# A change to a kernel

A Trainium2 kernel in raw Bass. Each change is traced through the code before it is run; then its result is given, and at the end why.

## The inputs

From the reference program:

~~~python
D_MODEL = 1024
BATCH = 1
SEQ = 256
DEPTH = 1
SSD_INNER = 2 * D_MODEL
SSD_HEAD_DIM = 64
SSD_HEADS = SSD_INNER // SSD_HEAD_DIM
SSD_GROUPS = 8
SSD_HEADS_PER_GROUP = SSD_HEADS // SSD_GROUPS
SSD_STATE = 128
SSD_CONV = 4
SSD_CHUNK = 128
SSD_CONV_DIM = SSD_INNER + 2 * SSD_GROUPS * SSD_STATE
SC_WIDTH = D_MODEL
SC_KERNEL = 3
N_EXPERTS = 64
TOP_K = 8
N_EXPERT_GROUPS = 8
TOPK_EXPERT_GROUPS = 4
D_EXPERT = 256
ROUTED_SCALE = 2.5
MOE_BLOCK = 128
LN_EPS = 1e-5
RMS_EPS = 1e-5
ALPHA = (2.0 * DEPTH) ** 0.25
BETA = (8.0 * DEPTH) ** -0.25
_IN_SIZES = (SSD_INNER, SSD_CONV_DIM, SSD_HEADS, SC_WIDTH, SC_WIDTH, SC_WIDTH, D_MODEL, D_MODEL)
IN_COLS = int(sum(_IN_SIZES))
IN_SPLITS = [int(v) for v in np.cumsum(_IN_SIZES)[:-1]]
DEPTH_2 = 2
HEAD_DIM = 64
FOX_HEADS = 8
FOX_WIDTH = FOX_HEADS * HEAD_DIM
POOL_GROUPS = 4
POOL_WINDOWS = (2, 4, 8, 16)
POOL_WIDTH = D_MODEL - FOX_WIDTH
POOL_GROUP_DIM = POOL_WIDTH // POOL_GROUPS
Q_BLOCK = 128
DECAY_LORA = 64
def setup_inputs(seed=0):
    out = dict(first_inputs(seed))
    for name, value in second_inputs(seed + 1).items():
        if name != "x":
            out[name + "_2"] = value
    return out
def setup_inputs(seed=0):
    import zlib
    import numpy as np
    out = dict(_drawn_inputs(seed))
    spreads = {}
    factors = {'ssd_conv_b': 8.0,
     'ssd_D': 7.569,
     'ssd_norm_w': 2.861,
     'hy_q_gain_2': 4.024,
     'hy_k_gain_2': 4.089,
     'rw_k_k_2': 6.462,
     'rw_ln_b_2': 6.932}
    for name, (base, spread) in spreads.items():
        noise = np.random.default_rng([zlib.crc32(name.encode()), seed]).standard_normal(out[name].shape)
        drawn = base * np.exp(spread * noise) if base else spread * noise
        out[name] = __import__('jax').numpy.asarray(drawn.astype(out[name].dtype))
    for name, factor in factors.items():
        out[name] = (out[name] * factor).astype(out[name].dtype)
    return out
~~~

## The kernel

This version passes the check below. Parts that the changes do not touch are left out, as marked.

~~~python
from contextlib import ExitStack
import numpy as np
import concourse.bass as bass
from concourse import mybir
from concourse.alu_op_type import AluOpType as ALU
ACT = mybir.ActivationFunctionType
F32 = mybir.dt.float32
F32R = mybir.dt.float32r
BF16 = mybir.dt.bfloat16
I32 = mybir.dt.int32
AX = mybir.AxisListType.X
P = 128
T = 256
D = 1024
ALPHA = 2.0 ** 0.25
TILE = 128
SLOT = 16 * TILE
RING = 7
NARROW = 4
RING_KB = 10
HI_KB = RING_KB + 8 * RING
HIS = 3
AREA = HI_KB + 8 * HIS
N_EXPERTS = 64
FIXED = 6
MORE = (68, 76, 84, 92, 8, 48)
# ... lines 27 to 31 left out
        self.flag, self.limit, self.after, self.items, self.adds = flag, limit, after, [], 0
class Queue:
# ... lines 34 to 37 left out
        self.flags = None
    def into(self):
        return self.open[-1].items if self.open else self.items
    def do(self, after, emit):
        count = self.side if self.open else self.main
        for b in self.open:
            b.adds += 1
        count.count += 1
        self.into().append((tuple(flat(after)), emit, count, 1))
        return (count, count.count)
# ... lines 48 to 52 left out
        self.flags = (tuple(flat(after)), row)
        self.items.append(("flags",))
    def branch(self, flag, limit, after=()):
# ... lines 56 to 86 left out
    def act(self, after, out, in_, func=ACT.Copy, **kw):
        return self.do(after, lambda e: e.activation(out, in_, func, **kw))
    def tt(self, after, out, a, b, op):
        return self.do(after, lambda e: e.tensor_tensor(out, a, b, op=op))
    def ts(self, after, out, a, s1, op0, s2=None, op1=ALU.bypass, **kw):
        return self.do(after, lambda e: e.tensor_scalar(out, a, s1, s2, op0=op0, op1=op1, **kw))
    def stt(self, after, out, a, s, b, op0, op1):
        return self.do(after, lambda e: e.scalar_tensor_tensor(out, a, s, b, op0=op0, op1=op1))
    def copy(self, after, out, a):
        return self.do(after, lambda e: e.tensor_copy(out, a))
# ... lines 97 to 100 left out
    def mm(self, after, *calls):
        def emit(e):
            for out, lhsT, rhs, start, stop in calls:
                ins = e.matmul(out, lhsT, rhs, start=start, stop=stop, skip_group_check=True)
            return ins
        return self.do(after, emit)
# ... lines 107 to 121 left out
        self.t, self.free = t, []
# ... lines 123 to 126 left out
        self.index, self.key, self.tiles, self.split = index, key, tiles, split
        self.done = []
class Core:
# ... lines 130 to 150 left out
        return self.nc.alloc_sbuf_tensor_at(name, list(shape), dt, offset=self.base + int(kb * 1024))
    def load(self, out, in_, after=(), queue=None):
# ... lines 153 to 157 left out
        self.sp.append((list(flat(after)), lambda e: e.dma_start(out, in_).then_inc(load.sem, 16)))
# ... lines 159 to 184 left out
class Stream:
    def __init__(self, core, plan, wts, experts):
        self.core, self.experts = core, experts
# ... lines 188 to 192 left out
        at = [RING_KB + 8 * i for i in range(RING)] + [AREA + k for k in MORE] + [HI_KB + 8 * i for i in range(HIS)]
        self.raw = [core.buf(f"wraw{i}", kb, [P, SLOT]) for i, kb in enumerate(at)]
        self.lo = [core.buf(f"wlo{i}", kb, [P, SLOT], F32R) for i, kb in enumerate(at[:RING])]
        self.hi = [core.buf(f"whi{i}", HI_KB + 8 * i, [P, SLOT], F32R) for i in range(HIS)]
        self.before = [()] * len(at)
        sems = [Count(f"ring{i}", core.sem(f"ring{i}")) for i in range(len(at))]
        user = [None] * len(at)
        hi_user = [None] * HIS
        at = turn = wide = nsplit = 0
# ... lines 202 to 243 left out
        _, place, part, group = s.key
# ... lines 245 to 260 left out
    def split(self, s, engine=None):
        core, last = self.core, s.hi_prev
        engine = engine or self.lo_engines[s.index % len(self.lo_engines)]
        s.lo = self.lo[s.place]
        a = core.act.act([s.landed, last.done if last else []], s.hi[:, 0:s.n], s.raw[:, 0:s.n])
        b = engine.tt([a], s.lo[:, 0:s.n], s.raw[:, 0:s.n], s.hi[:, 0:s.n].bitcast(F32), ALU.subtract)
        s.ready = [a, b]
    def take(self, key):
        s = self.slots[self.next]
        assert s.key == key, (s.key, key)
        self.next += 1
        self.issue(s.index + len(self.raw))
        self.look(s, self.lead - self.late)
        return s
# ... lines 275 to 280 left out
    def ahead(self, upto, engine=None, now=None):
# ... lines 282 to 291 left out
GROUPS_OF = {"f": [], "s": [], "p": [], "q": []}
for kind, size, number in (("f", 2, FIXED // 2), ("s", 1, SOLO), ("p", 2, (N_EXPERTS - FIXED - SOLO - 4 * QUAD) // 2), ("q", 4, QUAD)):
    first = sum(len(g) for gs in GROUPS_OF.values() for g in gs)
    GROUPS_OF[kind] = [tuple(range(p, p + size)) for p in range(first, first + size * number, size)]
FLAGS = [g for gs in GROUPS_OF.values() for g in gs]
KINDS = {kind: iter(gs) for kind, gs in GROUPS_OF.items()}
GROUPS = [next(KINDS[k]) for k in "fffqsqsqsqpqsqssqsqsppppppq"]
ROUNDS = {1: 2, 2: 4, 4: 3}
PARAMS = []
def param(name, n):
    at = sum(k for _, k in PARAMS)
# ... lines 303 to 305 left out
C_CONVW = param("ssd_conv_w", 128)
# ... lines 307 to 310 left out
C_LN1G = param("ln1_g", 8)
# ... lines 312 to 328 left out
C_KA = param("rw_k_a", 8)
C_RK = param("rw_r_k", 8)
NPAR = sum(k for _, k in PARAMS)
def plan():
    out = []
    def add(key, tiles, split=True):
        out.append((key, tiles, split))
    def pair(key, mat, m0, nk=8, split=True):
# ... lines 337 to 352 left out
    for what, mat, m0 in (("sc_b", "w_in", 6176), ("sc_out", "w_sc_out", 0), ("gb", "w_in", 10272)):
# ... lines 354 to 377 left out
        for half in range(2):
# ... lines 379 to 382 left out
    def across(key, mat, m0, split=True):
        for half in range(2):
            add((key, half), [(mat, P * k, m0 + P * m) for k in range(4 * half, 4 * half + 4) for m in range(4)], split)
    def ffn(n):
        for m in range(22):
            add(("gate_up", n, m), [(f"{w}{n}", P * k, P * m) for k in range(8) for w in ("ffn_gate", "ffn_up")])
        tiles = [(f"ffn_down{n}", P * k, P * m) for m in range(8) for k in range(22)]
# ... lines 390 to 401 left out
    for i, k0 in enumerate((4, 6, 0, 2)):
# ... lines 403 to 455 left out
def layer(S, keys, x, evac, banks, nk=8, steps=2, half=None):
    K = S.core
    hi, lo, ready = x
    mts = {}
    mine = {}
    for key in keys:
        tiles = list(enumerate(S.find(key).tiles))
        n = len(tiles) // 2
        mine[key] = tiles if half is None else tiles[n * half:n * (half + 1)]
        for _, (mat, _, m0) in mine[key]:
            mts.setdefault((mat, m0), len(mts))
    for key in keys:
        s = S.find(key) if half else S.take(key)
        nt = len(mine[key])
        for n, (t, (mat, k0, m0)) in enumerate(mine[key]):
            mt, k = mts[mat, m0], k0 // P
            pairno, odd = divmod(mt, 2)
            first, last = k == 0 and odd == 0, k == nk - 1
# ... lines 474 to 494 left out
    for _ in main:
        for _ in range(per):
# ... lines 497 to 502 left out
    for _ in gen:
        for _ in range(n - 1):
# ... lines 505 to 511 left out
        for _ in gen:
            pass
def halves(ap):
    return ap.rearrange("p (i t) -> p i t", i=2)
def split_x(K, xh, xl, k, x32, after, eng=None):
# ... lines 517 to 521 left out
        self.K, self.bank, self.eps = K, bank, eps
# ... lines 523 to 527 left out
        self.done = self.K.pe.mm([ready, b.free if first else []], *[
            (b[:, i:i + 1], tile[:, P * i:P * (i + 1)], self.K.c["mean"][:, 0:1], first and i == 0, last) for i in range(2)])
# ... lines 530 to 534 left out
        K, b = self.K, self.bank
        t = K.act.act([self.done, self.early], self.cols, b[:, 0:2], ACT.Sqrt, bias=K.par[:, C_EPS + self.eps:C_EPS + self.eps + 1])
        b.free = [t]
        return K.dve.recip([t], self.cols, self.cols)
    def row(self, t):
        K, b = self.K, self.bank
        t = K.pe.mm([t, b.free], *[(b[:, P * i:P * (i + 1)], self.cols[:, i:i + 1].to_broadcast([P, P]), K.c["ident"][:, :], i == 0, True) for i in range(2)])
        return b[:, 0:T], t
def layer_norm(K, src, ready, sq, bm, bv, sq_free, out, dst=None, mean=None, gain=None):
    dst = dst or src
    made = []
# ... lines 546 to 557 left out
        bm.free = [made]
    if gain:
        _, gmean, bg, tile, spare = gain
        a = K.dve.ts([t, gmean[1]], spare, bm[:, 0:T], gmean[0], ALU.mult)
        a = K.dve.stt([a, tg], tile, bg[:, 0:T], 1.0 / D, spare, ALU.mult, ALU.subtract)
        bm.free, bg.free = [made, a], [a]
# ... lines 564 to 573 left out
    bv.free = [late[7][1]]
# ... lines 575 to 577 left out
def modulation(K, S, i, share=False):
# ... lines 579 to 595 left out
        K.prod_free = [t]
# ... lines 597 to 600 left out
        K.mod_ready[j] = K.dve.stt([t, K.t_par], K.mod[:, j:j + 1], K.acc[:, j:j + 1], plus, K.par[:, C_BADA + j:C_BADA + j + 1], ALU.add, ALU.add)
def first_block(K, S):
    pe, act, dve, pool = K.pe, K.act, K.dve, K.pool
    B = K.banks
# ... lines 605 to 612 left out
    K.csil = csil = K.buf("csil", A + 64, [P, D])
# ... lines 614 to 624 left out
    K.scr = K.buf("scr", A + 115, [P, D], BF16)
# ... lines 626 to 629 left out
    K.prod = K.buf("prod", A + 96, [P, D])
    K.prod_free, K.prod_also = [], []
    t_x = K.load(xf[:, :, :], K.ins["xT"].rearrange("p (j t) -> p j t", t=T))
    setup(K)
    par, t_par, ident = K.par, K.t_par, K.c["ident"]
    K.t_csil = K.load(csil[:, :], K.ins["c"].to_broadcast([P, D]))
    S.issue(1)
    t_mask = K.load(mask[:, :], K.cst("mask"), queue=act)
    K.t_csil = act.act([K.t_csil], csil[:, :], csil[:, :], ACT.Silu)
# ... lines 639 to 641 left out
    made = [dve.tt([t], xf[:, j, :], xf[:, j, :], B[0][:, 0:T], ALU.subtract) for j in range(8)]
    mods = [modulation(K, S, j, True) for j in range(8)]
    S.lead = 1
# ... lines 645 to 655 left out
    for j in range(8):
# ... lines 657 to 667 left out
        tiles = [(B[m // 2][:, T * (m % 2):T * (m % 2 + 1)], slice(TILE * m, TILE * (m + 1))) for m in range(16)]
        for m, (o, w) in enumerate(tiles):
            first = j == 0 and m % 2 == 0
            pe.mm([s.ready[0], h_ready[j], made if m == 0 else t_r if m == 14 else []],
                  (o, s.hi[:, w], h_hi[:, j, :], first, False), (o, s.hi[:, w], h_lo[:, j, :], False, False))
        done = [pe.mm([s.ready], (o, s.lo[:, w], h_hi[:, j, :], False, j == 7)) for o, w in tiles]
# ... lines 674 to 676 left out
        B[i].free = [act.act([done[2 * i + 1], K.prod_free], ch[:, 2 * i:2 * i + 2, :], halves(B[i][:, :]))]
# ... lines 678 to 680 left out
        b.free = [dve.tt([done[9 + 2 * i], B[i].free], o, halves(b[:, :]), o, ALU.mult)]
# ... lines 682 to 688 left out
    def steps_dt():
# ... lines 690 to 707 left out
        t1 = dve.ts([t, ta], dA[:, :], d, K.small[0:32, 0:1], ALU.mult, -1.0, ALU.mult)
        t2 = dve.fill([t], z2, 0.0)
# ... lines 710 to 713 left out
        tt = pe.tr([t3, K.t_cst, b.free], ident,
                   *[(b[:, 32 * i:32 * (i + 1)], d[:, P * i:P * (i + 1)]) for i in range(2)],
                   *[(b[:, 64 + 32 * i:96 + 32 * i], Acs[:, P * i:P * (i + 1)]) for i in range(2)])
        t4 = dve.copy([tt], dtT[:, :, :], b[:, 0:64].rearrange("p (i h) -> p i h", i=2))
        t5 = dve.copy([tt], AcsT[:, :, :], b[:, 64:128].rearrange("p (i h) -> p i h", i=2))
        b.free = [t4, t5]
# ... lines 720 to 725 left out
        for made, o, t in late:
            made.append(act.act([t], o, o, ACT.Silu))
        late.clear()
    def conv(dst, tile0, made):
        def evac(pairno, bank, done):
            t, js = [], (2 * pairno, 2 * pairno + 1)
            src = [bank[:, T * i:T * (i + 1)] for i in range(2)]
            for i, j in enumerate(js):
                f = tile0 + j
                t.append(act.act([done, t_par], dst[:, j, :], src[i], ACT.Identity, bias=par[:, C_CONVB + f:C_CONVB + f + 1],
                                 scale=par[:, C_CONVW + 96 + f:C_CONVW + 97 + f]))
# ... lines 737 to 752 left out
    def ssd():
# ... lines 754 to 772 left out
        def decay(n):
# ... lines 774 to 777 left out
            for j in range(2):
                te.append(act.act([tr, E_free.get(n - 2)], E[:, r, j, 0:T], bank[:, T * j:T * (j + 1)], ACT.Relu, scale=-1.0,
                                  bias=AcsT[:, 0, h0 + j:h0 + j + 1]))
                te.append(act.act([tr, E_free.get(n - 2)], E[:, r, j, T:384], bank[:, T * j + P:T * (j + 1)], ACT.Relu,
                                  scale=-1.0, bias=AcsT[:, 1, h0 + j:h0 + j + 1]))
# ... lines 783 to 847 left out
        for _ in range(later):
# ... lines 849 to 870 left out
    def evac_gb(i):
        def evac(_, bank, done):
            q = i % 2
            t = act.act([done, gate_free[q]], gate[:, q, :, :], halves(bank[:, :]), ACT.Tanh, scale=0.5)
            t2 = pool.ts([t], gate[:, q, :, :], gate[:, q, :, :], 0.5, ALU.mult, 0.5, ALU.add)
            o = yb[:, 2 * i:2 * i + 2, :]
            t2 = pool.tt([t2, yb_made[2 * i]], o, o, gate[:, q, :, :], ALU.mult)
# ... lines 878 to 881 left out
    def evac_ga(i):
        def evac(_, bank, done):
            o = ga[:, 2 * i:2 * i + 2, :]
            t = act.act([done, yb_made], o, halves(bank[:, :]), ACT.Tanh, scale=0.5)
            t2 = pool.ts([t], o, o, 0.5, ALU.mult, 0.5, ALU.add)
# ... lines 887 to 897 left out
    K.prod, K.prod_also = K.buf("prod2", A + 44, [P, D]), y_made
# ... lines 899 to 904 left out
    def evac_z(g):
        def evac(_, bank, done):
            q, y = g % 2, xs[:, 2 * g:2 * g + 2, :]
            t = act.act([done, tz_free[q]], tz[:, q, :, :], halves(bank[:, :]), ACT.Silu)
            t2 = dve.tt([t, y_made], y, y, tz[:, q, :, :], ALU.mult)
            tz_free[q] = [t2]
            g_made.append(t2)
            sq_made[g] = act.act([t2, sq_free[q]], sqz[:, q, :, :], y, ACT.Square)
# ... lines 913 to 921 left out
    def roots(n):
        o, b = r8[:, 4 * n:4 * n + 4, :], ms[n]
        t = act.act([st["ms"], y_made], o, b[:, 0:8].rearrange("p (g i) -> p g i", i=2), ACT.Sqrt, scale=4.0, bias=par[:, C_EPS:C_EPS + 1])
        b.free = [t]
# ... lines 926 to 928 left out
    def norm_y(groups):
        def lo(f, i, a):
            yn_free[i] = [a, dve.tt([a], y_lo[:, f, :], yn[:, i, :], y_hi[:, f, :].bitcast(F32), ALU.subtract)]
            y_ready.append(yn_free[i])
        late = None
        for g in groups:
# ... lines 935 to 939 left out
            for i in range(2):
                f = 2 * g + i
                t = dve.stt([t_b, g_made[g], yn_free[i]], yn[:, i, :], xs[:, f, :], par[:, C_NORM + f:C_NORM + f + 1],
                            b[:, T * (g % 2):T * (g % 2 + 1)], ALU.mult, ALU.mult)
                made.append(t)
                if late:
                    lo(*late)
# ... lines 947 to 949 left out
        lo(*late)
# ... lines 951 to 983 left out
    x1 = K.buf("x1", A + 40, [P, 8, T])
# ... lines 985 to 989 left out
    t_xa = act.act([t_xa], xa[:, :, :], xa[:, :, :], ACT.Copy, scale=ALPHA)
    v_ready = []
    def evac_o(pairno, bank, done):
        for i in range(2):
            j = 2 * pairno + i
            v_ready.append(dve.stt([done, t_xa, K.mod_ready[16 + j]], v[:, j, :], bank[:, T * i:T * (i + 1)],
                                   K.mod[:, 16 + j:17 + j], xa[:, j, :], ALU.mult, ALU.add))
        return v_ready[-2:]
    gains, scale = par[:, C_LN1G:C_LN1G + 8], K.mod[:, 32:40]
# ... lines 999 to 1003 left out
    ln_mean, ln_two = K.small[:, 16:18], K.small[:, 18:20]
    ln = dict(w_sq=w_sq, w_v=w_v, bs=bs, mean=ln_mean, two=ln_two)
    def prepare_mean():
        b = B[6]
        t = pe.mm([b.free], (b[:, 0:16], K.c["mean"][:, :], par[:, C_LN1G:C_LN1G + 16], True, True))
        b.free = st["ln"] = [dve.do([t], lambda e: e.tensor_reduce(ln_mean, b[:, 0:16].rearrange("p (n j) -> p n j", n=2), AX, ALU.add))]
        t = dve.ts([st["ln"]], b0[:, :], par[:, C_LN1B:C_LN1B + 8], ln_mean[:, 1:2], ALU.subtract)
        t1 = dve.tt([t], two8[:, 0, :], b0[:, :], b0[:, :], ALU.mult)
        t2 = dve.tt([t], two8[:, 1, :], b0[:, :], gains, ALU.mult)
        st["ln"] = [t1, t2, dve.fill([], w_sq[:, :, 0], 1.0 / D), dve.stt([], w_sq[:, :, 1], gains, 1.0 / D, gains, ALU.mult, ALU.mult),
                    dve.fill([], w_v[:, :, 0], 1.0 / D), dve.ts([], w_v[:, :, 1], gains, 1.0 / D, ALU.mult),
                    dve.ts([t2], w_v[:, :, 2], two8[:, 1, :], 1.0 / D, ALU.mult), dve.tt([t, K.mod_ready[32:40]], bs[:, :], b0[:, :], scale, ALU.mult)]
    def prepare_two():
        b = B[7]
        t = pe.mm([st["ln"], b.free], (b[:, 0:16], K.c["mean"][:, :], two8[:, :, :].rearrange("p n j -> p (n j)"), True, True))
        t = dve.do([t], lambda e: e.tensor_reduce(ln_two, b[:, 0:16].rearrange("p (n j) -> p n j", n=2), AX, ALU.add))
        b.free = [t]
# ... lines 1021 to 1033 left out
        S.before[i] = m_ready
    S.late = 0
    return v, t_m, t_v, ln
def moe(K, S, v, t_m, t_v, ln, norm):
    pe, act, dve = K.pe, K.act, K.dve
    B, A, R = K.banks, AREA, AREA + 56
    par, ident = K.par, K.c["ident"]
# ... lines 1041 to 1045 left out
    x1 = K.buf("x1", A + 40, [P, 8, T])
# ... lines 1047 to 1049 left out
    hs_hi = K.buf("hs_hi", A + 65, [P, 2, T], F32R)
    hs_lo = K.buf("hs_lo", A + 115, [P, 2, T], F32R)
# ... lines 1052 to 1055 left out
    balpha = K.buf("ln_balpha", A + 67, [P, 8])
# ... lines 1057 to 1063 left out
    for j in range(8):
        t_d.append(dve.tt([t_m], v[:, j, :], v[:, j, :], bm[:, 0:T], ALU.subtract))
        if j == 0:
            a = dve.copy([t_v], vc[:, :, 0:3], bv[:, 0:6].rearrange("p (i n) -> p i n", i=2))
            bv.free = [a]
        if j in (1, 2):
            o = vc[:, :, j]
            a = dve.stt([a], o, mean, (ln["mean"][:, 0:1], ln["two"][:, 1:2])[j - 1], o, ALU.mult, ALU.subtract)
            if j == 1:
                t_nm = a
    bm.free = [t_d]
# ... lines 1075 to 1083 left out
    def some_e(n):
        for j in range(len(e_made), n):
            e_made.append(dve.stt([t_nm, t_d[j]], h2[:, j, :], v[:, j, :], par[:, C_LN1G + j:C_LN1G + j + 1], bn[:, 0:T], ALU.mult, ALU.add))
    t_alpha = dve.ts([], balpha[:, :], par[:, C_LN1B:C_LN1B + 8], ALPHA, ALU.mult)
    some_e(4)
    a = dve.copy([t_sq], sc[:, :, 0:2], bs[:, 0:4].rearrange("p (i n) -> p i n", i=2))
    bs.free = [a]
    t_r = act.act([a], r, var, ACT.Sqrt, bias=par[:, C_EPS:C_EPS + 1])
    t = dve.tt([t_gb], w, nm, nm, ALU.mult)
    a = dve.tt([a, t], gg, gg, w, ALU.subtract)
# ... lines 1094 to 1096 left out
    a = dve.stt([a], gg, ngb, -2.0, gg, ALU.mult, ALU.add)
    a = dve.tt([a], gg, gg, r, ALU.mult)
    a = act.act([a], r1, gg, ACT.Sqrt, bias=ln["two"][:, 0:1])
    early = act.act([t_r], K.small[:, 20:21], ln["two"][:, 0:1], ACT.Sigmoid)
    some_e(8)
    bn.free = e_made
# ... lines 1103 to 1108 left out
    for j in range(8):
        t = act.act([t_r1, t_sq], q[:, j, :], b1[:, 0:T], ACT.Identity, scale=ln["bs"][:, j:j + 1], bias=K.mod[:, 24 + j:25 + j])
        a = dve.stt([t_rr], h2[:, j, :], h2[:, j, :], K.mod[:, 32 + j:33 + j], brr[:, 0:T], ALU.mult, ALU.mult)
        h2_ready.append(dve.tt([a, t], h2[:, j, :], h2[:, j, :], q[:, j, :], ALU.add))
    b1.free, brr.free = [t], [a]
    for j in range(8):
        t_hi.append(act.act([h2_ready[j]], h2_hi[:, j, :], h2[:, j, :]))
    s = S.take("router")
# ... lines 1117 to 1133 left out
    M = K.buf("M", R + 4, [P, 2, 64], BF16)
# ... lines 1135 to 1137 left out
    G = K.buf("G", R + 5, [P, 2, 64])
    Gs = K.buf("Gs", R + 5.5, [P, 2, 2, 64], F32R)
    rm = K.buf("rm", R + 6.5, [P, 2, 64])
    rmT = K.buf("rmT", R + 7, [64, T], BF16)
    flags = K.buf("flags", R + 7.5, [1, len(GROUPS)], I32)
# ... lines 1143 to 1148 left out
    Pi = K.buf("Pi", R + 2.5, [64, 64])
    Pib = K.buf("Pib", R + 2.75, [64, 64], BF16)
    rmTu = K.buf("rmTu", R + 3, [64, T], BF16)
    kc = K.buf("kc", R + 3.75, [64, 2])
    cb = K.buf("cb", R + 3.875, [64, 2], BF16)
    GT = K.buf("GT", R, [64, T])
    t_sig = act.act([t], sig[:, :, :], halves(b[:, 0:P]), ACT.Sigmoid)
    b.free = [t_sig]
    t = dve.copy([K.t_late], tri[:, :], K.c["tri"])
    t_bf = [t, dve.fill([], ones[:, :], 1.0), dve.copy([K.t_cst], one_of[:, :], ident[0:64, 0:64])]
    def split_h2(n):
        for j in range(len(h2_split), n):
            h2_split.append([t_hi[j], dve.tt([t_hi[j]], h2_lo[:, j, :], h2[:, j, :], h2_hi[:, j, :].bitcast(F32), ALU.subtract)])
    bias = K.c["router_bias"]
    split_h2(4)
    t = dve.tt([t_sig, K.t_late], bi[:, :, :], sig[:, :, :], bias.unsqueeze(1).to_broadcast([P, 2, 64]), ALU.add)
    t = [dve.do([t], lambda e, i=i, g=g: e.max(out=g8[:, 8 * i + g, :], in_=bi[:, i, 8 * g:8 * g + 8]))
# ... lines 1166 to 1168 left out
    both = [slice(8 * i, 8 * i + 8) for i in range(2)]
    other = [gs[:, a].unsqueeze(1).to_broadcast([P, 8, 8]) for a in both]
    one = [gs[:, a].unsqueeze(2).to_broadcast([P, 8, 8]) for a in both]
    t1 = [dve.tt([t], eq[:, a, :], other[i], one[i], ALU.is_equal) for i, a in enumerate(both)]
    t2 = [dve.tt([t], gt[:, a, :], other[i], one[i], ALU.is_gt) for i, a in enumerate(both)]
    before = K.c["before"].rearrange("p (g h) -> p g h", g=8)
    t1 = [dve.tt([t1[i]], eq[:, a, :], eq[:, a, :], before, ALU.mult) for i, a in enumerate(both)]
    t = [dve.tt([t1[i], t2[i]], gt[:, a, :], gt[:, a, :], eq[:, a, :], ALU.add) for i, a in enumerate(both)]
    t = dve.do([t], lambda e: e.tensor_reduce(cnt[:, :], gt[:, :, :], AX, ALU.add))
    t = dve.ts([t], cnt[:, :], cnt[:, :], 4.0, ALU.is_ge, -1e30, ALU.mult)
    t = [dve.tt([t], bm[:, i, :].rearrange("p (g h) -> p g h", g=8), bi[:, i, :].rearrange("p (g h) -> p g h", g=8),
                cnt[:, a].unsqueeze(2).to_broadcast([P, 8, 8]), ALU.add) for i, a in enumerate(both)]
    t = [dve.do([t[i]], lambda e, i=i: e.max(out=mx[:, i, :], in_=bm[:, i, :])) for i in range(2)]
    t = [dve.do([t[i]], lambda e, i=i: e.match_replace(out=mr[:, i, :], in_to_replace=mx[:, i, :], in_values=bm[:, i, :], imm_value=-2e30))
         for i in range(2)]
    t_M = [dve.tt([t[i]], M[:, i, :], mr[:, i, :], bm[:, i, :], ALU.is_lt) for i in range(2)]
    hs_ready = []
    st = {}
    def evac_gate(_, bank, done):
        st["g"] = act.act([done], hs[:, :, :], halves(bank[:, :]), ACT.Silu)
        return [st["g"]]
    def evac_up(_, bank, done):
        t = dve.tt([done, st["g"]], hs[:, :, :], halves(bank[:, :]), hs[:, :, :], ALU.mult)
        for i in range(2):
            hs_ready.append(split_x(K, hs_hi, hs_lo, i, hs[:, i, :], [t]))
# ... lines 1194 to 1196 left out
    for n, b in enumerate((B[4], B[5], B[6], B[2])):
        i, q = divmod(n, 2)
        t = pe.tr([b.free, h2_ready], ident, *[(b[:, P * f:P * (f + 1)], h2[:, 4 * q + f, P * i:P * (i + 1)]) for f in range(4)])
        o = slice(512 * q, 512 * (q + 1))
        t1 = act.act([t], n_hi[:, i, o], b[:, :])
        t2 = dve.tt([t1], n_lo[:, i, o], b[:, :], n_hi[:, i, o].bitcast(F32), ALU.subtract)
        b.free = [t2]
        n_made.append(t2)
# ... lines 1205 to 1213 left out
    free = {"xg0": [], "xg1": [], "sg": [hs_ready], "hm": [hs_ready]}
    made = {}
    def onehot(g, j, q):
        n = len(g)
        w = P // n
        made["P"] = dve.tt([made["rm"], K.t_late, free.get(f"P{q}")], Pm[:, q, :, :].rearrange("p i (e s) -> p i e s", e=n),
                           made["places"][:, :, g[0]:g[0] + n].unsqueeze(3).to_broadcast([P, 2, n, w]),
                           iota[:, w * j:w * (j + 1)].unsqueeze(1).unsqueeze(1).to_broadcast([P, 2, n, w]), ALU.is_equal)
    def gather(q):
        out = []
        for half in range(2):
# ... lines 1225 to 1229 left out
            out.append(act.act([t], o, src) if half == 0 else dve.copy([t], o, src))
            b.free = [out[-1]]
        made[f"xg{q}"] = out
    def places(g, j, q, z):
        n = len(g)
        w = P // n
        b = B[7]
        t = pe.mm([b.free, t_rm, made["P"], t_G, t_bf],
                  *[(b[w * e:w * (e + 1), 0:T], one_of[:, g[e]:g[e] + 1].to_broadcast([64, w]), rmT[:, :], True, True) for e in range(n)],
                  *[(b[:, T:T + 2 * n], Pm[:, q, i, :], Gs[:, i, :, g[0]:g[0] + n], False, i == 1) for i in range(2)])
        free[f"P{q}"] = [t]
        a = dve.ts([t, K.t_late, free.get(f"PT{z}")], PT[z], b[:, 0:T], K.c[f"slot{n}"][:, j:j + 1], ALU.is_equal)
        c = dve.do([t, free.get(f"gc{q}"), free.get("junk")],
                   lambda e: e.tensor_tensor_reduce(junk[:, 0:2 * n], b[:, T:T + 2 * n], K.c[f"of{n}"], 1.0, 0.0, ALU.mult, ALU.add,
                                                    gc[:, q:q + 1]))
        free["junk"] = [c]
        b.free = [a, c]
        made[f"PT{z}"], made[f"gc{q}"] = a, c
    def up(b, q, ws):
        n = len(ws) // 2
        w = P // n
        for half in range(2):
            calls = []
            for k in range(4 * half, 4 * half + 4):
                for e in range(n):
                    calls.append((b[w * e:w * (e + 1), :], xg[:, q, k, w * e:w * (e + 1)],
                                  ws[n * half + e].raw[:, 512 * (k % 4):512 * (k % 4 + 1)], k == 0, k == 7))
            mine = ws[n * half:n * (half + 1)]
            t = pe.mm([b.free if half == 0 else [], made[f"xg{q}"], [s.ready for s in mine]], *calls)
            for s in mine:
                s.done.append(t)
        free[f"xg{q}"] = [t]
        made["up"] = t
    def middle(b, q):
        t = act.act([made["up"], free.get("sg")], sg[:, :], b[:, 0:T], ACT.Silu)
        t = dve.stt([t, made[f"gc{q}"], free.get("hm")], hm[:, :], sg[:, :], gc[:, q:q + 1], b[:, T:2 * T], ALU.mult, ALU.mult)
        b.free = free["sg"] = free[f"gc{q}"] = [t]
        made["hm"] = t
    def turn(b):
        t = pe.tr([b.free, made["hm"]], ident, *[(b[:, P * k:P * (k + 1)], hm[:, P * k:P * (k + 1)]) for k in range(2)])
        free["hm"] = [t]
        t = act.act([t, free.get("hmT")], hmT[:, :, :], b[:, 0:T].rearrange("p (k s) -> p k s", k=2))
        b.free = [t]
        made["hmT"] = t
    def down(q, ws):
        out, w = [], P // len(ws)
        for n in range(2):
            b, o = B[5 + n], slice(512 * n, 512 * (n + 1))
            t = pe.mm([b.free, made["hmT"], [s.ready for s in ws]],
                      *[(b[w * e:w * (e + 1), :], hmT[:, k, w * e:w * (e + 1)], s.raw[:, D * k + 512 * n:D * k + 512 * (n + 1)],
                         k == 0, k == 1) for k in range(2) for e, s in enumerate(ws)])
            a = act.act([t, free[f"y{q}"]], y_hi[:, q, o], b[:, :])
            a = dve.tt([a], y_lo[:, q, o], b[:, :], y_hi[:, q, o].bitcast(F32), ALU.subtract)
            b.free = [a]
            out.append(a)
        for s in ws:
            s.done.append(t)
        free["hmT"] = [t]
        made[f"y{q}"] = out
    def combine(q, z):
        calls = []
        for m in range(8):
            o = acc[m // 2][:, T * (m % 2):T * (m % 2 + 1)]
            for y in (y_hi, y_lo):
                calls.append((o, y[:, q, P * m:P * (m + 1)], PT[z], False, False))
# ... lines 1295 to 1301 stand in the diff
                *[(bc[0:64, P + 64:P + 65], M[:, i, :], ones[:, 0:1], False, i == 1) for i in range(2)])
    own = K.c["own"]
    t_rm = dve.tt([t_c], rmU[:, :, :], halves(bc[:, 0:P]), M[:, :, :], ALU.mult)
    made["rm"], made["places"] = t_rm, rmU
    onehot(GROUPS[0], 0, 0)
    t1 = dve.tt([t_c], kb[:, :], bc[0:64, P:P + 64], K.c["bump"][0:64, :], ALU.add)
    t2 = dve.tt([t_c], kc[:, 0:1], bc[0:64, P + 64:P + 65], own[0:64, 0:1], ALU.add)
    t3 = dve.copy([t_c], cb[:, 0:1], bc[0:64, P + 64:P + 65])
    t4 = dve.copy([K.t_late], cb[:, 1:2], own[0:64, 1:2])
    bc.free = [t1, t2, t3, t_rm]
    t = dve.tt([t_M], G[:, :, :], sig[:, :, :], M[:, :, :], ALU.mult)
    t1 = dve.stt([t1, t2], tie[:, :], kb[:, :], kc[:, 0:1], K.c["upto"][0:64, :], ALU.is_equal, ALU.mult)
    t = dve.do([t], lambda e: e.tensor_reduce(gsum[:, :], G[:, :, :], AX, ALU.add))
    t1 = dve.stt([t1], kb[:, :], kb[:, :], kc[:, 0:1], tie[:, :], ALU.is_gt, ALU.add)
    t = dve.recip([t], gsum[:, :], gsum[:, :])
    t1 = dve.do([t1], lambda e: e.tensor_reduce(kc[:, 1:2], kb[:, :], AX, ALU.add))
    t_G = [dve.ts([t], G[:, i, :], G[:, i, :], gsum[:, i:i + 1], ALU.mult, 2.5, ALU.mult) for i in range(2)]
    t_Pi = dve.ts([t1, K.t_late], Pi[:, :], iota[0:64, 0:64], kc[:, 1:2], ALU.is_equal)
    t_Pib = dve.copy([t_Pi], Pib[:, :], Pi[:, :])
    drain(layer(S, ["sh_up"], (h2_hi, h2_lo, h2_split), evac_up, [B[1]]))
    S.before[RING + 4] = S.before[RING + 5] = [hs_ready]
    s_down = S.take("sh_down")
    free["y0"] = free["y1"] = [n_made, h2_split]
    gather(0)
    t_row = row(bq, t_r, r)
    t = pe.tr([bg.free, t_G], ident, *[(bg[0:64, P * i:P * (i + 1)], G[:, i, :]) for i in range(2)])
    t_G = bg.free = [dve.copy([t], GT[:, :], bg[0:64, 0:T])]
    t = pe.tr([bu.free, t_rm], ident, *[(bu[0:64, P * i:P * (i + 1)], rmU[:, i, :]) for i in range(2)])
    t_rmT = bu.free = [dve.copy([t], rmTu[:, :], bu[0:64, 0:T])]
    t = pe.mm([bc.free, t_Pib, t3, t4], (bc[0:1, 0:64], cb[:, 1:2], Pib[:, :], True, True), (bc[0:1, 64:P], cb[:, 0:1], Pib[:, :], False, True))
    t1 = dve.copy([t], order[:, :], bc[0:1, 0:64])
# ... lines 1333 to 1365 stand in the diff
            first = k == 0 and m % 2 == 0
# ... lines 1367 to 1373 stand in the diff
        q, r = i % 2, 1 - i % 2
        then = GROUPS[i + 1] if i + 1 < len(GROUPS) else None
        if i:
            wu = [S.take(("expert", p, half, g)) for half in range(2) for p in g]
            up(B[4], q, wu)
        if then:
            onehot(then, 0, r)
# ... lines 1381 to 1388 stand in the diff
            places(then, 0, r, r)
        wd = [S.take(("expert", p, 2, g)) for p in g]
        down(q, wd)
        flag = FLAGS.index(g)
        before = dict(free), [list(flat(b.free)) for b in B]
        for j in range(1, ROUNDS[len(g)]):
            for queue in (pe, act, dve):
                queue.branch(flag, P // len(g) * j, made["acc"] if j > 1 else [])
            onehot(g, j, q)
            gather(q)
            places(g, j, q, 2)
            up(B[7], q, wu)
            middle(B[7], q)
            turn(B[5])
            down(r, wd)
            combine(r, 2)
        for j in range(1, ROUNDS[len(g)]):
            for queue in (pe, act, dve):
                queue.close()
        for k, tokens in before[0].items():
            free[k] = list(dict.fromkeys(flat([free[k], tokens])))
        for b, tokens in zip(B, before[1]):
            b.free = list(dict.fromkeys(flat([b.free, tokens])))
    combine(q, q)
    v3 = K.buf("v3", A + 16, [P, 8, T])
    sq3 = K.buf("sq3", A + 32, [P, 8, T])
    x2 = K.buf("x2", A + 40, [P, 8, T])
    v_ready, x2_ready = [], []
    for j in range(8):
        v_ready.append(dve.stt([made["acc"], t_x1, K.mod_ready[40 + j]], v3[:, j, :], acc[j // 2][:, T * (j % 2):T * (j % 2 + 1)],
                               K.mod[:, 40 + j:41 + j], x1[:, j, :], ALU.mult, ALU.add))
        acc[j // 2].free = [v_ready[-1]]
    def out_x2(j, t):
        x2_ready.append(act.act([t], x2[:, j, :], v3[:, j, :], ACT.Identity, bias=par[:, C_LN2B + j:C_LN2B + j + 1],
                                scale=par[:, C_LN2G + j:C_LN2G + j + 1]))
        if j % 2:
            norm.pair(j // 2, x2, x2_ready[j - 1:], after)
    after = [made["acc"]] + [s.done for s in S.user[RING:]]
    S.ahead(S.next + HIS, K.pool)
    layer_norm(K, v3, v_ready, sq3, B[4], B[5], [made["acc"]], out_x2)
    return x2, x2_ready, after, norm
def layer_across(S, keys, x, evac, banks):
    K = S.core
    hi, lo, ready = x
    mine = [banks[(K.turn + i) % len(banks)] for i in range(2)]
    K.turn += 2
    for n, key in enumerate(keys):
        s = S.take(key)
        for q in range(4):
            k = 4 * n + q
            w = slice(512 * q, 512 * (q + 1))
            first, last = k == 0, k == 4 * len(keys) - 1
            for i in range(2):
                b, t = mine[i], slice(P * i, P * (i + 1))
                after = [s.ready, ready[k], b.free if first else []]
                if s.split:
                    tok = K.pe.mm(after, (b[:, :], hi[:, k, t], s.hi[:, w], first, False), (b[:, :], lo[:, k, t], s.hi[:, w], False, False),
                                  (b[:, :], hi[:, k, t], s.lo[:, w], False, last))
                else:
                    tok = K.pe.mm(after, (b[:, :], hi[:, k, t], s.raw[:, w], first, last))
# ... lines 1449 to 1453 left out
class Rms:
    def __init__(self, K, total, sq, r=None, gain=None, hi=None, lo=None):
        self.K, self.total, self.sq, self.r, self.gain, self.hi, self.lo = K, total, sq, r, gain, hi, lo
        self.ready = [None] * 8
        self.done = []
    def pair(self, n, x, ready, after=(), eng=None):
        K = self.K
        for j in (2 * n, 2 * n + 1):
            if self.hi is None:
                break
            c = K.par[:, self.gain + j:self.gain + j + 1]
            a = K.act.act([ready, after], self.hi[:, j, :], x[:, j, :], ACT.Copy, scale=c)
            b = K.dve.stt([a], self.lo[:, j, :], x[:, j, :], c, self.hi[:, j, :].bitcast(F32), ALU.mult, ALU.subtract)
# ... lines 1467 to 1472 left out
        self.done = [t] if eng is K.pool else [self.done, t]
    def sums(self):
        o = self.total[:, 0, :]
        self.done = [self.K.pool.tt(self.done, o, o, self.total[:, 1, :], ALU.add)]
    def finish(self, bank, parts):
        root = InverseRoot(self.K, bank, 1)
        for n, p in enumerate(parts):
# ... lines 1480 to 1485 left out
        bank.free = [t]
        return t, cols
def log1p_exp(dve, act, u, p, z, z2, t):
# ... lines 1489 to 1495 left out
    for c in (15, 13, 11, 9, 7, 5, 3):
        t = dve.stt([t], p, p, 2.0 / c, z2, ALU.add, ALU.mult)
    t = dve.stt([t], p, p, 2.0, z, ALU.add, ALU.mult)
# ... lines 1499 to 1504 left out
def fox(K, S, x2, x2_ready, after, norm, out):
    pe, act, dve, pool = K.pe, K.act, K.dve, K.pool
    B, A = K.banks, AREA
    par, ident = K.par, K.c["ident"]
# ... lines 1509 to 1519 left out
    small = K.buf("f_small", A + 69.25, [P, 8, 6])
    lg = K.buf("lg", A + 70, [P, 2, 2, 384])
    at = K.buf("at", A + 76, [P, 2, T])
# ... lines 1523 to 1534 left out
    h = (norm.hi, norm.lo, norm.ready)
# ... lines 1536 to 1549 left out
    def evac_f(_, bank, done):
        t = dve.tt([done, st["r"]], f[:, 0, :], bank[0:8, 0:T], r[0:8, :], ALU.mult)
        st["f"] = act.act([t], f[:, 0, :], f[:, 0, :], ACT.Identity, bias=par[0:8, C_FB:C_FB + 1])
        return [t]
    def steps_c():
        x, w, p, z, z2 = (f[:, i, :] for i in range(5))
        t = dve.stt([st["f"]], w, x, -1.0, x, ALU.mult, ALU.min)
        for t in log1p_exp(dve, act, w, p, z, z2, t):
            yield
        t = dve.stt([t], w, x, 0.0, p, ALU.min, ALU.subtract)
        t = dve.do([t, dve.fill([], z2, 0.0)], lambda e: e.tensor_tensor_scan(c[:, :], w, z2, 0.0, ALU.add, ALU.add))
        t2 = dve.ts([t], nc[:, :], c[:, :], -1.0, ALU.mult)
        for _ in range(4):
            yield
        b = B[7]
        tt = pe.tr([t, b.free], ident, *[(b[:, 8 * i:8 * (i + 1)], c[:, P * i:P * (i + 1)]) for i in range(2)])
        t3 = dve.copy([tt], cT[:, :, :], b[:, 0:16].rearrange("p (i h) -> p i h", i=2))
        b.free = [t3]
        st["c"] = [t2, t3]
# ... lines 1569 to 1571 left out
    def evac_qk(half):
        def evac(pairno, bank, done):
            j = 4 * half + 2 * pairno
            t = dve.tt([done, st["r"]], q[:, j:j + 2, :], halves(bank[:, :]), twice, ALU.mult)
# ... lines 1576 to 1592 left out
    def qk_norm():
# ... lines 1594 to 1597 left out
        t = act.act([t], r16[:, :], b[0:16, 0:T], ACT.Sqrt, bias=par[0:16, C_QKE:C_QKE + 1])
        b.free = [t]
        t_r = dve.recip([t], r16[:, :], r16[:, :])
        yield
        for j in range(4):
# ... lines 1603 to 1607 left out
            for m in range(2):
                n = j + 4 * m
                col = (C_QG, C_KG)[m]
                out.append(dve.stt([t, q_made[n]], q[:, n, :], q[:, n, :], par[:, col:col + 1], b[:, T * m:T * (m + 1)], ALU.mult, ALU.mult))
# ... lines 1612 to 1616 left out
    def attention():
        spans = ((0, P, 0), (P, 384, 1))
        p_made = {}
        def scores(j):
# ... lines 1621 to 1629 left out
            for e in range(2):
                h_, l = 2 * j + e, lg[:, j % 2, e, :]
                m = small[:, h_, :]
                made = []
                for a, z, i in spans:
                    made.append(dve.stt([t, st["c"], t_neg, lg_free.get((j - 2, e))], l[:, a:z], B[3 + e][:, a:z], cT[:, i, h_:h_ + 1],
# ... lines 1636 to 1638 left out
                for a, z, i in spans:
                    t2 = dve.do([made[i]], lambda e_, l=l, a=a, z=z, i=i, m=m: e_.tensor_reduce(m[:, i:i + 1], l[:, a:z], AX, ALU.max, negate=True))
                    sums.append(act.act([t2], l[:, a:z], l[:, a:z], ACT.Exp, bias=m[:, i:i + 1], accum_out=m[:, 2 + i:3 + i]))
                t2 = dve.recip([sums], m[:, 4:6], m[:, 2:4])
                p_made[j, e] = [dve.ts([t2], l[:, a:z], l[:, a:z], m[:, 4 + i:5 + i], ALU.mult) for a, z, i in spans]
# ... lines 1644 to 1651 left out
        def values(j):
            b = B[5]
            t = pe.mm([p_made[j, 0], p_made[j, 1], v_made, b.free],
                      *[(b[64 * e:64 * (e + 1), P * i:T], v[:, i, P * j + 64 * e:P * j + 64 * (e + 1)], pT[:, e, T * i:(T, 384)[i]], i == 0, i == 1)
                        for i in range(2) for e in range(2)])
            pT_free[:] = [t]
            m = j % 2
            t = dve.tt([t, og_made[j], at_free[m]], at[:, m, :], b[:, 0:T], og[:, j, :], ALU.mult)
            b.free = [t]
            cat_ready[j] = at_free[m] = split_x(K, cat_hi, cat_lo, j, at[:, m, :], [t])
# ... lines 1662 to 1665 left out
        for j in range(4):
            turn(j)
            yield
            values(j)
# ... lines 1670 to 1672 left out
    def evac_v(i, bank, done):
        v_made[i] = act.act([done, st["rT"]], v[:, i, :], bank[:, :], ACT.Copy, scale=st["cols"][:, i:i + 1])
        return [v_made[i]]
    u_made = [None] * 2
    def evac_u(i, bank, done):
        u_made[i] = act.act([done, st["rT"]], u[:, i, :], bank[:, :], ACT.Copy, scale=st["cols"][:, i:i + 1])
        return [u_made[i]]
    def evac_og(pairno, bank, done):
        o = og[:, 2 * pairno:2 * pairno + 2, :]
        t = dve.tt([done, st["r"]], o, halves(bank[:, :]), twice, ALU.mult)
        a = act.act([t], o, o, ACT.Tanh, scale=0.5)
# ... lines 1684 to 1700 left out
    def mixed():
        s = S.take("pool")
        for g in range(4):
            b = dense[K.turn % 3]
            K.turn += 1
            wh, wl = s.hi[:, P * g:P * (g + 1)], s.lo[:, P * g:P * (g + 1)]
            t = pe.mm([s.ready, pl_ready[g], b.free], (b[:, 0:T], wh, pl_hi[:, g, :], True, False), (b[:, 0:T], wh, pl_lo[:, g, :], False, False),
                      (b[:, 0:T], wl, pl_hi[:, g, :], False, True))
            if g == 3:
                s.done.append(t)
            t = act.act([t], pl[:, g, :], b[:, 0:T], ACT.Copy, scale=par[:, C_PSC + g:C_PSC + g + 1])
# ... lines 1712 to 1716 left out
    def project(n):
        s = S.take(("hy_out", n))
        for t, (_, k0, m0) in enumerate(s.tiles):
            k, m = k0 // P, m0 // P
            b = four[m // 2]
            o = b[:, T * (m % 2):T * (m % 2 + 1)]
            wh, wl = s.hi[:, P * t:P * (t + 1)], s.lo[:, P * t:P * (t + 1)]
            first, last = n == 0 and t % 2 == 0 and m % 2 == 0, n == 3 and t % 2 == 1
            tok = pe.mm([s.ready if t == 0 else [], b.free if first else [], cat_ready[k]],
                        (o, wh, cat_hi[:, k, :], first, False), (o, wh, cat_lo[:, k, :], False, False), (o, wl, cat_hi[:, k, :], False, last))
            if last and m % 2:
                i = slice(m - 1, m + 1)
                e = dve.tt([tok], x2[:, i, :], halves(b[:, :]), x2[:, i, :], ALU.add)
# ... lines 1730 to 1736 left out
    S.lo_engines = (pool,)
# ... lines 1738 to 1742 left out
    for n, _ in enumerate(fill):
# ... lines 1744 to 1747 left out
    S.lo_engines = (dve,)
# ... lines 1749 to 1754 left out
def ffn(K, S, n, x, x_ready, norm, out, after=()):
    pe, act, dve, pool = K.pe, K.act, K.dve, K.pool
    B, A = K.banks, AREA
# ... lines 1758 to 1762 left out
    h = (norm.hi, norm.lo, norm.ready)
    twice = norm.r.unsqueeze(1).to_broadcast([P, 2, T])
    m_ready = []
    free, sg_free = [[], []], [[], []]
# ... lines 1767 to 1781 left out
    def evac(m, bank, done):
        rest()
        t = dve.tt([done, st["r"], sg_free[m % 2], after], sg[:, m % 2, :, :], halves(bank[:, :]), twice, ALU.mult)
# ... lines 1785 to 1809 left out
    ready = [None] * 8
# ... lines 1811 to 1815 left out
def rwkv(K, S, x, x_ready, norm, out):
    pe, act, dve, pool = K.pe, K.act, K.dve, K.pool
    B, A, Q = K.banks, AREA, RING_KB + 8 * NARROW
    par, ident = K.par, K.c["ident"]
# ... lines 1820 to 1852 left out
    (rr, t_r), _ = norm.finish(B[7], [norm.total[:, 0, :], norm.total[:, 1, :], norm.sq[:, 0, :], norm.sq[:, 1, :]])
# ... lines 1854 to 1863 left out
    def mix(c, after=()):
# ... lines 1865 to 1869 left out
    def halve(c, after=()):
        pairs = [slice(2 * n, 2 * n + 2) for n in range(4)]
        made = [act.act([mixed[c][pair], after], mix_hi[c][:, pair, :], mixes[c][:, pair, :]) for pair in pairs]
# ... lines 1873 to 1878 left out
    first = mix("w")
# ... lines 1880 to 1884 left out
    B[7].free = [h_made]
    drain(mix("a"), mix("k"))
    st = {}
    S.lead = 1
# ... lines 1889 to 1943 left out
        ss.free = t = act.act([t], o, ss[:, 0:8].rearrange("p (i h) -> p i h", i=2), ACT.Sqrt)
# ... lines 1945 to 1947 left out
    def prepare(n):
# ... lines 1949 to 1954 left out
        for i in range(2):
            o, c = slice(T * i, T * (i + 1)), j + i
            tka.append(act.act([a_made[c], t_omka, t_low1, tmp_free[q]], quads(tk[:, o]), both(bk, c, 1, 1), ACT.Identity,
                               scale=par[:, C_KA + c:C_KA + c + 1], bias=cols[:, c:c + 1]))
# ... lines 1959 to 1970 left out
        b.free = kk
# ... lines 1972 to 1981 left out
        for i, _ in enumerate(part):
# ... lines 1983 to 2011 left out
        for i, n, bank, done in held:
# ... lines 2013 to 2079 left out
        for half in range(2):
# ... lines 2081 to 2089 left out
        b.free = [st["bonus"]]
    def beside(main, *sides):
        for i, _ in enumerate(main):
# ... lines 2093 to 2131 left out
    def scale(c):
# ... lines 2133 to 2137 left out
    up = lambda q: upper[1 - q]
# ... lines 2139 to 2172 left out
    def gate():
        s = S.take("g2")
        for i in range(2):
# ... lines 2176 to 2186 left out
            t1 = pool.tt([t_ln, bv_made[i]], bv[:, i, :], bv[:, i, :], lnb[:, :], ALU.add)
# ... lines 2188 to 2222 left out
    def outs(i, half):
# ... lines 2224 to 2228 left out
        hi, lo = (o[:, 4 * half:4 * half + 4, P * i:P * (i + 1)] for o in (o_hi, o_lo))
# ... lines 2230 to 2238 left out
    def values(c):
        for half in range(2):
            b = ry(c, half)
            st["av", c, half] = pe.mm([G_made[c], V_made[c], b.free], *[
                (b[r_, 64 * (n % 8):64 * (n % 8) + 64], Gm[c][vr(c), n, r_], UV[vr(c), c, 64 * n:64 * n + 64], n % 8 == 0, c == 0)
                for n in hs(half) for r_ in [slice(0, P) if n % 8 == 0 else ur(c)]])
            yield
# ... lines 2246 to 2268 left out
    first = chained(values(0), products(1, st["rk"], dve))
# ... lines 2270 to 2381 left out
def pack(i):
# ... lines 2383 to 2415 left out
    at = 0
# ... lines 2417 to 2423 left out
    for e in range(N_EXPERTS):
        up = np.concatenate([i["w_gate"][0][e], i["w_up"][0][e]], axis=1)
# ... lines 2426 to 2464 left out
def setup(K):
# ... lines 2466 to 2468 left out
    at = 0
# ... lines 2470 to 2477 left out
    at = NPAR
# ... lines 2479 to 2494 left out
def program(nc, ins, out):
    with ExitStack() as ctx:
# ... lines 2497 to 2499 left out
        first, mix, second = ffn_norm(K, 0), rwkv_norm(K), ffn_norm(K, 1)
# ... lines 2501 to 2521 left out
~~~

## The check

Each version is built for the chip and then run in the instruction-level simulator with its race detector on. The run must end, and the outputs must be finite and agree with the reference within bounds. A version can fail by a data race, a semaphore race, a deadlock, NaN or inf, wrong values, a read of memory that it has not written, or a refusal by the build. The simulator fills memory that was never written with NaN and refuses most reads of bytes that still belong to an earlier tile. The race detector takes semaphore waits and drains, with what follows from them, as order. Queue order serves between TensorE's matmuls and transposes, except in the row-tile case below; on another engine it does not order a compute instruction's write after an earlier compute instruction's read, whatever the distance. It also counts as data races, when nothing orders them, two engines on one PSUM bank and 32-partition quadrant, reads included; two matmuls from different row tiles of one tiling mode into one bank and quadrant; and two Pool instructions in which different Q7 cores both read or both write the same 16 partitions, the cores being counted from each operand's start partition. A wait on an engine's compute instruction covers its earlier compute instructions. Most reads of SBUF or PSUM bytes last written under another tensor's name are refused, padding included.

## Change 1, to the kernel above

~~~diff
--- before.py
+++ after.py
@@ -1295,7 +1295,7 @@
         t = pe.mm([made[f"y{q}"], made[f"PT{z}"]], *calls)
         free[f"y{q}"] = free[f"PT{z}"] = [t]
         made["acc"] = t
-    bc, bq, bg, bu = B[7], B[3], B[2], B[0]
+    bc, bq, bg, bu = B[7], B[4], B[2], B[0]
     t_c = pe.mm([bc.free, t_bf, t_M], (bc[:, 0:64], tri[:, :], M[:, 0, :], True, True),
                 (bc[:, 64:P], ones[:, :], M[:, 0, :], False, False), (bc[:, 64:P], tri[:, :], M[:, 1, :], False, True),
                 *[(bc[0:64, P:P + 64], ones[:, 0:64], M[:, i, :], False, i == 1) for i in range(2)],
@@ -1333,33 +1333,8 @@
     S.order, S.order_ready = order, [t1]
     t2 = dve.copy([t], K.small[0:1, 0:64], bc[0:1, 64:P])
     bc.free = [t1, t2]
-    wu = [S.take(("expert", p, half, GROUPS[0])) for half in range(2) for p in GROUPS[0]]
-    up(B[4], 0, wu)
-    t = pe.mm([t_G, t_Pi], *[(bg[:, 64 * i:64 * (i + 1)], GT[:, P * i:P * (i + 1)], Pi[:, :], i == 0, True) for i in range(2)])
-    t = dve.copy([t], Gs[:, :, 0, :], halves(bg[:, 0:P]))
-    t_G = dve.tt([t], Gs[:, :, 1, :], halves(bg[:, 0:P]), Gs[:, :, 0, :].bitcast(F32), ALU.subtract)
-    bg.free = [t_G]
-    t = pe.mm([bc.free, t_Pib, t_rmT], *[(bc[:, 64 * i:64 * (i + 1)], rmTu[:, P * i:P * (i + 1)], Pib[:, :], i == 0, True) for i in range(2)],
-              (bc[0:64, P:P + T], Pib[:, :], rmTu[:, :], False, True))
-    a = dve.copy([t], rm[:, :, :], halves(bc[:, 0:P]))
-    t1 = dve.copy([t], rmT[:, :], bc[0:64, P:P + T])
-    bc.free = t_rm = [a, t1]
-    made["rm"], made["places"] = t_rm, rm
-    places(GROUPS[0], 0, 0, 0)
-    t_flags, at = [], [0, 0]
-    for kind in GROUPS_OF.values():
-        f, o = slice(at[0], at[0] + len(kind) * len(kind[0])), slice(at[1], at[1] + len(kind))
-        at = [f.stop, o.stop]
-        t_flags.append(dve.do([t2], lambda e, f=f, n=len(kind[0]), o=o: e.tensor_reduce(
-            flags[:, o], K.small[0:1, f].rearrange("p (g e) -> p g e", e=n), AX, ALU.max)))
-    t_x1 = []
-    for j in range(8):
-        a = dve.stt([t_row], x1[:, j, :], v[:, j, :], par[:, C_LN1G + j:C_LN1G + j + 1], bq[:, 0:T], ALU.mult, ALU.mult)
-        t_x1.append(act.act([a, t_alpha], x1[:, j, :], x1[:, j, :], ACT.Identity, bias=balpha[:, j:j + 1], scale=ALPHA))
-    bq.free = [a]
-    free["y0"] = free["y1"] = [free["y0"], t_x1]
-    def shared_down():
-        for n, (_, k0, m0) in enumerate(s_down.tiles):
+    def shared_down(n0):
+        for n, (_, k0, m0) in list(enumerate(s_down.tiles))[n0:n0 + 8]:
             m, k = m0 // P, k0 // P
             o = B[m // 2][:, T * (m % 2):T * (m % 2 + 1)]
             wh, wl = s_down.hi[:, P * n:P * (n + 1)], s_down.lo[:, P * n:P * (n + 1)]
@@ -1367,7 +1342,34 @@
             t = pe.mm([s_down.ready, hs_ready[k], B[m // 2].free if first else []],
                       (o, wh, hs_hi[:, k, :], first, False), (o, wh, hs_lo[:, k, :], False, False),
                       (o, wl, hs_hi[:, k, :], False, False))
-        s_down.done.append(t)
+        s_down.done = [t]
+    t_x1 = []
+    for j in range(8):
+        a = dve.stt([t_row], x1[:, j, :], v[:, j, :], par[:, C_LN1G + j:C_LN1G + j + 1], bq[:, 0:T], ALU.mult, ALU.mult)
+        t_x1.append(act.act([a, t_alpha], x1[:, j, :], x1[:, j, :], ACT.Identity, bias=balpha[:, j:j + 1], scale=ALPHA))
+    bq.free = [a]
+    free["y0"] = free["y1"] = [free["y0"], t_x1]
+    shared_down(0)
+    t = pe.mm([bc.free, t_Pib, t_rmT, t_G, t_Pi],
+              *[(bc[:, 64 * i:64 * (i + 1)], rmTu[:, P * i:P * (i + 1)], Pib[:, :], i == 0, True) for i in range(2)],
+              *[(bc[:, 384 + 64 * i:448 + 64 * i], GT[:, P * i:P * (i + 1)], Pi[:, :], False, True) for i in range(2)],
+              (bc[0:64, P:P + T], Pib[:, :], rmTu[:, :], False, True))
+    shared_down(8)
+    t1 = dve.copy([t], rmT[:, :], bc[0:64, P:P + T])
+    a = dve.copy([t], Gs[:, :, 0, :], halves(bc[:, 384:512]))
+    t_G = dve.tt([a], Gs[:, :, 1, :], halves(bc[:, 384:512]), Gs[:, :, 0, :].bitcast(F32), ALU.subtract)
+    a = dve.copy([t], rm[:, :, :], halves(bc[:, 0:P]))
+    bc.free = t_rm = [a, t1, t_G]
+    made["rm"], made["places"] = t_rm, rm
+    places(GROUPS[0], 0, 0, 0)
+    wu = [S.take(("expert", p, half, GROUPS[0])) for half in range(2) for p in GROUPS[0]]
+    up(B[4], 0, wu)
+    t_flags, at = [], [0, 0]
+    for kind in GROUPS_OF.values():
+        f, o = slice(at[0], at[0] + len(kind) * len(kind[0])), slice(at[1], at[1] + len(kind))
+        at = [f.stop, o.stop]
+        t_flags.append(dve.do([t2], lambda e, f=f, n=len(kind[0]), o=o: e.tensor_reduce(
+            flags[:, o], K.small[0:1, f].rearrange("p (g e) -> p g e", e=n), AX, ALU.max)))
     for q in (pe, act, dve):
         q.load_flags(t_flags, flags[:, :])
     for i, g in enumerate(GROUPS):
@@ -1381,8 +1383,6 @@
         middle(B[4], q)
         if i:
             combine(r, r)
-        else:
-            shared_down()
         turn(B[7])
         if then:
             gather(r)
~~~

### Trace

1. The diff in order.
 - `bq` goes from `B[3]` to `B[4]`.
 - The early expert take and `up(B[4], 0, wu)`, the separate G matmul into `bg` (B[2]), the rm/rmT matmul into `bc` (B[7]), `places`, the flag reductions and the x1 loop leave their old places.
 - `shared_down` takes `n0` and covers 8 tiles per call. It sets `s_down.done = [t]` instead of appending.
 - The new order is: x1 loop, `shared_down(0)`, one `bc` matmul group with G at columns 384:512, `shared_down(8)`, DVE copies, `places`, takes and `up`, then flags.
 - The `else: shared_down()` in the expert loop goes.

2. `bq = B[4]`. Could the row broadcast hit a live bank? The n transposes use B[4], B[5], B[6], B[2], each ending with `b.free = [t2]`, the DVE subtraction that follows ACT's read. `row`'s definition and the banks of `gather` are left out. The old call on B[3] used the same helper, whose printed results are read under the token `t_row`. From `row(bq, t_r, r)` to the x1 loop, the printed lines write B[7], B[2] and B[0]. The x1 loop reads `bq[:, 0:T]` on DVE for j=0, 3 and 7, each waiting `t_row`, and sets `bq.free = [a]` for j=7, whose count covers the earlier ones. `up(B[4], 0, wu)` waits `b.free` at half 0. In the old order `up(B[4])` stood before x1 and would have clobbered it; now it stands after, so the bank is closed on both sides.

3. Is `shared_down(0)` entitled to B[0]..B[3] this early? `first = k == 0 and m % 2 == 0`, and the first matmul of each bank waits `B[m // 2].free`.
 - B[0] is `bu`; its free is the DVE copy into `rmTu`.
 - B[2] is `bg`; its free is the DVE copy into `GT`. The later G matmul no longer uses `bg`, so no second tenant remains.
 - B[1] is freed by the sh_up layer with what `evac_up` returns (a line left out); the old `shared_down` used that same record.
 - B[3] carries its previous user's record, which old `row` on B[3] relied on.
 After the calls nothing printed borrows B[0..3] before combine. `acc` is accumulated with start False, so the shared sums remain.

4. Do the halves cover all tiles? `list(enumerate(...))[0:8]` and `[8:16]` keep n as the original index, so `wh = s_down.hi[:, P*n:P*(n+1)]` runs columns 0..1023, then 1024..2047. Eight m times two k makes 16 tiles. If tiles run k-major, call one holds k=0 and m=0..7, opening four banks. If m-major, call one holds m=0..3 and opens two, and call two opens the rest. In both cases the even m at k=0 comes before its odd neighbour, and start clears the bank once. A new bank opened in the second call uses the same `.free` records, which the intervening B[7] group does not alter.

5. Does the plain assignment to `s_down.done` lose a release? It holds tile 7's token after call one and tile 15's after call two. Between the calls there is no `take`, so no issue or split reads the intermediate value. PE completes in order, so the later token covers both. The expert takes now follow the assignment, which gives later slot users a filled list. No lazy holder of the old list shows: `load` uses `list(flat(after))`.

6. The B[7] group, in columns: 0:128 rm, 128:384 rmT, 384:512 G. That is 512 fp32, exactly one 2 KiB bank with no overlap. The first matmul has start True with 128 output partitions, so it clears all four quadrants. The i=1 one at 64:128 has start False on clear bits and overwrites. G goes at 384:448 then 448:512 with False: do stale bits add old data? The Trainium skill's PSUM page says a first-matmul flag clears the whole bank on the quadrants written, and a matmul without it overwrites where the bit is clear. The columns are disjoint, so each group starts fresh. The rmT part on partitions 0..63 uses clear columns too. Every operand here has 64 contraction rows starting at partition 0, so there is one row tile. fp32 pairs with fp32 (`GT`, `Pi`) and bf16 with bf16 (`rmTu`, `Pib`).

7. Waits for that group are `[bc.free, t_Pib, t_rmT, t_G, t_Pi]`. `bc.free` is `[t1, t2]` from the order and small copies, `t_G` is still the GT copy, and `t_Pi` the is_equal result. Every SBUF operand therefore has its writer waited on.

8. Readers of B[7]: the rmT copy waits `t`; the Gs hi copy waits `t`; the Gs lo subtraction waits `[a]`, which is that hi copy and implies `t`; the rm copy waits `t`. `bc.free = t_rm = [a, t1, t_G]` lists rm, rmT and Gs lo. `halves(bc[:, 384:512])` is [P,2,64], matching `Gs[:, :, 0, :]`. `a` is rebound only after its use by `t_G`. `places` waits `b.free, t_rm, made["P"], t_G, t_bf`, flattened, so a bare token works. While DVE reads B[7], PE's second `shared_down` writes only within B[0..3]: different banks.

9. The x1 writes moved earlier; do they lose a wait over an older tenant of A+40..A+48? DVE has already executed `dve.copy([t], order...)`, which waits the PE matmul issued after sh_up, gather(0), row and both transposes. All those PE reads are complete by then. The PE work dropped ahead of x1 is `up`, the G and rm groups and `places`, which read xg, raw expert slots, GT, Pi, rmTu, Pib, one_of, rmT, Pm and Gs. These are live alongside x1 afterwards in the old order as well. `x1` reads `v`, and y's overwrite stays guarded by `free["y0"] = [free["y0"], t_x1]`.

10. The flags moved: `t2` is not rebound between its copy and `t_flags`. No printed instruction between writes `K.small[0:1, 0:64]`. `load_flags` still follows. `S.order_ready` holds its own earlier token.

11. A cycle? `shared_down(0)` on PE waits hs_ready, s_down.ready and bank frees, all issued earlier. DVE's x1 waits `t_row`, issued earlier on PE. The Gs copies wait the B[7] group, which needs only earlier DVE tokens. `up` waits xg and expert loads; their SP waits name earlier users, and `S.order` was set before. Everything points backwards.

12. Loop entry, i=0: `middle(B[4], 0)` uses `made["up"]`, `made["gc0"]` set by `places`. `turn(B[7])` waits `b.free = [a, c]` from `places`. At i=1 `combine` adds onto acc after `shared_down` in PE order. First round j=1 of group 0 also adds after it.

13. The forecast is a clean run. The riskiest access is the G output sharing B[7] with rm and rmT; the start True on the rm matmul over all 128 partitions, with disjoint columns and `bc.free = t_rm = [a, t1, t_G]`, closes it. Residual doubt rests on the left-out helpers `row` and `gather` and on tenants near A+40.

Verdict before the run: it passes the check (chance of passing: 87 in 100).

### Result

The version passed the check.

## Why change 1 passed

A near version failed with a data race:

~~~text
PsumBankConflict: PSUM bank conflict (core 0): DVE READ(ps4) and the earlier PE WRITE(ps4) both use PSUM bank 4, partitions 0-31, and nothing orders them: the earlier instruction is PE instruction #3409 and engine DVE is only synchronized with PE instructions through #3400.
Prior Instruction I-5702 :  PE Matmult wait:S[ring10]>=16 out=[dt.float32@ps4_set:[[512, 64], [1, 512]]] in=[dt.float32@wraw9_58_set:[[2048, 128], [1, 512]], dt.float32@xg_180_set+512:[[2048, 128], [1, 64]]] start_tensor_calc=False stop_tensor_calc=False tile_size=(128, 64) tile_position=(0, 0) 
[cut]
~~~

From that version to this one:

~~~diff
--- before.py
+++ after.py
@@ -1344,4 +1344,10 @@
                       (o, wl, hs_hi[:, k, :], False, False))
         s_down.done = [t]
+    t_x1 = []
+    for j in range(8):
+        a = dve.stt([t_row], x1[:, j, :], v[:, j, :], par[:, C_LN1G + j:C_LN1G + j + 1], bq[:, 0:T], ALU.mult, ALU.mult)
+        t_x1.append(act.act([a, t_alpha], x1[:, j, :], x1[:, j, :], ACT.Identity, bias=balpha[:, j:j + 1], scale=ALPHA))
+    bq.free = [a]
+    free["y0"] = free["y1"] = [free["y0"], t_x1]
     shared_down(0)
     t = pe.mm([bc.free, t_Pib, t_rmT, t_G, t_Pi],
@@ -1365,10 +1371,4 @@
         t_flags.append(dve.do([t2], lambda e, f=f, n=len(kind[0]), o=o: e.tensor_reduce(
             flags[:, o], K.small[0:1, f].rearrange("p (g e) -> p g e", e=n), AX, ALU.max)))
-    t_x1 = []
-    for j in range(8):
-        a = dve.stt([t_row], x1[:, j, :], v[:, j, :], par[:, C_LN1G + j:C_LN1G + j + 1], bq[:, 0:T], ALU.mult, ALU.mult)
-        t_x1.append(act.act([a, t_alpha], x1[:, j, :], x1[:, j, :], ACT.Identity, bias=balpha[:, j:j + 1], scale=ALPHA))
-    bq.free = [a]
-    free["y0"] = free["y1"] = [free["y0"], t_x1]
     for q in (pe, act, dve):
         q.load_flags(t_flags, flags[:, :])
~~~

The change moves `bq` from `B[3]` to `B[4]`, the bank that `up(B[4], 0, wu)` fills for the first expert group. The danger is a DVE read of the row in bank 4 while, or after, the expert matmuls write it.

What keeps it right is position. The x1 loop, which reads `bq[:, 0:T]`, and `bq.free = [a]` both stand before `up(B[4], 0, wu)`. In `up`, the first half waits `b.free if half == 0 else []`, so PE waits for the last DVE read of the row, and the semaphore count covers the seven earlier ones.

The near version has the x1 loop after `up` and after the flag reductions. There `up` picks up a `B[4].free` recorded before those reads. The reads wait only for `t_row`, an older PE instruction. The message says this: DVE READ(ps4) against PE WRITE(ps4), the PE instruction being #3409 while DVE is synchronized only through #3400. The named matmul reads `wraw9` and `xg`, so it is one of `up`'s.

The deciding rule is the checker's, given in the message: two engines on one PSUM bank and quadrant with nothing ordering them. The Trainium skill's PSUM page states the same rule for the chip, with an error status and wrong data.

The trace in hindsight. The forecast was right. Step 2 decided it: it saw that the x1 reads and `bq.free = [a]` now precede `up(B[4], 0, wu)`, which waits that record, and that the opposite order would have clobbered the row. The near version's message confirms this.

False in step 2: "for j=0, 3 and 7". The loop reads `bq[:, 0:T]` for all eight values of j. False in step 9: "These are live alongside x1 afterwards in the old order as well". In the old order `GT`, `Pi`, `Pib` and `rmTu` had their last printed PE reads before the x1 loop. The printed offsets settle it for `GT`, `Pi`, `Pib` and `rmTu`: they start at `R`, which is A+56, or above, while x1 fills A+40 to A+48.

Steps 2, 3 and 9 rest partly on left-out lines (`row`, `gather`, evacuation returns, tenants near A+40). The pass settles those doubts for the simulator only.

To carry over. When a short-lived PSUM result moves to a bank that a later matmul group also uses, check that its last read and the update of the bank's free record stand before the call that takes that record as its wait.
